# A change to a kernel

A Trainium2 kernel in raw Bass. Each change is traced through the code before it is run; then its result is given, and at the end why.

## The inputs

From the reference program:

~~~python
D_MODEL = 1024
BATCH = 1
SEQ = 256
DEPTH = 4
N_MIXERS = 3
N_A = (DEPTH + 2) // 3
N_B = (DEPTH + 1) // 3
N_C = DEPTH // 3
BLOCK = 128
N_META = 16
PAD = BLOCK - N_META
NEG = -1e30
DEEPNORM_ALPHA = (2.0 * DEPTH) ** 0.25
DEEPNORM_BETA = (8.0 * DEPTH) ** -0.25
LN_EPS = 1e-5
RMS_EPS = 1e-6
FOX_HEADS = 16
FOX_HEAD_DIM = 64
FOX_GATE_BIAS = 4.0
SWA_Q_HEADS = 16
SWA_KV_HEADS = 2
SWA_HEAD_DIM = 64
WINDOW = 128
ROPE_THETA = 500000.0
ROPE_DIM = SWA_HEAD_DIM // 4
MLA_HEADS = 16
MLA_Q_LORA = 384
MLA_KV_LORA = 256
MLA_NOPE = 64
MLA_ROPE = 32
MLA_V = 64
MLA_ROPE_THETA = 10000.0
D_FF = 2816
CONV_W = 3
kernel_name = "hybrid_fox_swa_mla_convffn_trunk"
~~~

The reference program's inputs, by name, type and shape:

~~~text
x: float32 [1, 256, 1024]
meta_tokens: float32 [16, 1024]
ln1_g: float32 [4, 1024]
ln1_b: float32 [4, 1024]
ln2_g: float32 [4, 1024]
ln2_b: float32 [4, 1024]
fox_w_in: float32 [2, 1024, 3088]
fox_b_f: float32 [2, 16]
fox_w_o: float32 [2, 1024, 1024]
swa_w_in: float32 [1, 1024, 1280]
swa_sinks: float32 [1, 16]
swa_w_o: float32 [1, 1024, 1024]
mla_w_a: float32 [1, 1024, 672]
mla_g_q: float32 [1, 384]
mla_g_kv: float32 [1, 256]
mla_w_uq: float32 [1, 384, 1536]
mla_w_ukv: float32 [1, 256, 2048]
mla_w_o: float32 [1, 1024, 1024]
ffn_w_in: float32 [4, 1024, 5632]
ffn_conv_w: float32 [4, 3, 5632]
ffn_conv_b: float32 [4, 5632]
ffn_w_out: float32 [4, 2816, 1024]
~~~

## The kernel

This version passes the check below. Parts that the changes do not touch are left out, as marked.

~~~python
from contextlib import ExitStack
import numpy as np
import concourse.bass as bass
from concourse import mybir
F32 = mybir.dt.float32
F32R = mybir.dt.float32r
ALU = mybir.AluOpType
ACT = mybir.ActivationFunctionType
P = 128
D = 1024
DC = D // P
SEQ = 256
N_META = 16
# ... lines 14 to 19 left out
HEADS = 16
HD = 64
ROPE_DIM = HD // 4
WINDOW = 128
Q_LORA, KV_LORA, MLA_ROPE = 384, 256, 32
# ... lines 25 to 32 left out
AHEAD = RING - 1
BANKS = 4
X_PARTS = 2
ROW = 320
PAIRS = HEADS // 2
CHUNKS = ((0, N_META), (N_META, N_META + P), (N_META + P, T))
SCOL = (0, 16, 160, 432)
SW = SCOL[3]
PCOL = (0, P, 3 * P)
# ... lines 42 to 45 left out
K_ROWS = {"fox": HD + 1, "swa": HD, "mla": HD + MLA_ROPE}
SCALE = {"fox": HD ** -0.5, "swa": HD ** -0.5, "mla": (HD + MLA_ROPE) ** -0.5}
class Stage:
    def __init__(self, name, panels, units, body=None, banks=BANKS):
        self.name, self.panels, self.units, self.banks = name, panels, units, banks
        self.body = body or len(panels)
        self.turns = len(panels) // self.body
        self.body_units = units // self.turns
    def new_units(self, j):
        before = {u for p in self.panels[:j] for u, _, _ in p}
# ... lines 56 to 68 stand in the diff
    return Stage(name, [[(3 * j + u, t, k) for u, t, k in one] for j in range(DC)], 3 * DC, 4)
# ... lines 70 to 76 stand in the diff
    u = p = 0
    layers = []
    for kind in KINDS:
        stages = {}
        for s in MIXER[kind] + FFN:
            stages[s.name] = (s, u, p)
            u += s.units
            p += len(s.panels)
        layers.append(stages)
    return layers, u, p
LAYERS, N_UNITS, _ = plan()
# ... lines 88 to 104 left out
CONST, N_CONST = const_columns()
INITS = 7
def build_program(nc, x, weights, consts, out):
    with ExitStack() as ctx:
        def sb(name, shape, dt=F32):
            return ctx.enter_context(nc.sbuf_tensor(name, shape, dt))
        def sem(name):
            return ctx.enter_context(nc.semaphore(name))
# ... lines 113 to 117 left out
        with nc.sbuf_tensor("keys", [P, HEADS, T], F32) as keys:
            pass
        hid2 = sb("hid2", [P, 2, FC - FA, ROW], F32R)[:, :, :, 0:T]
        queries = sb("queries", [P, HEADS, T])
        q_rope = sb("q_rope", [P, 4, T])
# ... lines 123 to 134 left out
        gated = sb("gated", [P, T])
# ... lines 136 to 139 left out
        ps = ctx.enter_context(nc.psum_tensor("ps", [P, 8, 512], F32))
# ... lines 141 to 153 left out
        panel_done, bank_free = sem("panel_done"), sem("bank_free")
# ... lines 155 to 161 left out
        taken, scored, masked, negated = sem("taken"), sem("scored"), sem("masked"), sem("negated")
# ... lines 163 to 165 left out
        v_turned, v_copied = sem("v_turned"), sem("v_copied")
        ones_row, decay_moved = sem("ones_row"), sem("decay_moved")
        gate_done, gate_act, decay_done = sem("gate_done"), sem("gate_act"), sem("decay_done")
        swapped, roped, rope_key = sem("swapped"), sem("roped"), sem("rope_key")
# ... lines 170 to 174 left out
        dve_own, act_own, pool_own = sem("dve_own"), sem("act_own"), sem("pool_own")
        class Own:
# ... lines 177 to 188 left out
            def link(self, ins):
                ins.then_inc(self.s, 1)
                self.k += 1
                value = self.i * self.per + (self.off + self.k) if self.looping else self.base + self.k
                self.eng.wait_ge(self.s, value)
        def bank(p, n=BANKS):
            return ps[:, p % n, 0:T]
# ... lines 196 to 205 left out
        def turns(eng, n, emit, first=0):
# ... lines 207 to 213 left out
        def _(sp):
# ... lines 215 to 236 left out
        def _(pe):
            def panel(s, u0, p0, i, j, rhs, ready, t0):
                pn = i * s.body + (p0 + j)
                b = bank(p0 + j, s.banks)[:, t0:T]
                if not (isinstance(pn, int) and pn < s.banks):
                    pe.wait_ge(bank_free, pn - (s.banks - 1))
                tiles = s.panels[j]
                new = set(s.new_units(j))
                for n, (u, t, k) in enumerate(tiles):
                    un = i * s.body_units + (u0 + u)
                    first = u in new
                    if first:
                        pe.wait_ge(lo_ready, un + 1)
                        new.discard(u)
                    if ready is not None and j == 0 and isinstance(i, int) and i == 0:
                        ready(k)
                    slot = (u0 + u) % RING
                    whi, wlo = w_hi[slot][:, t * P:(t + 1) * P], w_lo[slot][:, t * P:(t + 1) * P]
                    xhi, xlo = (x_part[:, t0:T] for x_part in rhs(k))
                    m = pe.matmul(b, whi, xhi, start=n == 0, stop=False)
                    if first and not (isinstance(un, int) and un == 0):
                        m.then_inc(w_used, 1)
                    pe.matmul(b, whi, xlo, start=False, stop=False)
                    m = pe.matmul(b, wlo, xhi, start=False, stop=n == len(tiles) - 1)
                m.then_inc(panel_done, 1)
            def leading_panels(s, u0, p0, rhs, ready, count, t0):
                for k in range(DC):
                    ready(k)
                    for j in range(count):
                        b, slot = bank(p0 + j)[:, t0:T], (u0 + j) % RING
                        if k == 0:
                            if p0 + j >= BANKS:
                                pe.wait_ge(bank_free, p0 + j - (BANKS - 1))
# ... lines 270 to 277 left out
                        if k == DC - 1:
                            m.then_inc(panel_done, 1)
            def gemm(layer, name, rhs, ready=None, after=None, lead=0, straight=False):
                s, u0, p0 = LAYERS[layer][name]
                t0 = LAST_FROM.get(name, 0) if layer == DEPTH - 1 else 0
                def turn(i):
                    for j in range(s.body):
                        if isinstance(i, int) and i == 0 and j < lead:
                            if j == 0:
                                leading_panels(s, u0, p0, rhs, ready, lead, t0)
                        else:
                            panel(s, u0, p0, i, j, rhs, ready, t0)
                        if after is not None:
                            after(i, j)
                if straight:
                    for i in range(s.turns):
                        turn(i)
                elif lead:
                    turn(0)
                    turns(pe, s.turns, turn, first=1)
                else:
                    turns(pe, s.turns, turn)
# ... lines 300 to 303 left out
            def from_latent(first):
                return lambda k: (hid_hi[:, LAT + first + k, :], hid_lo[:, LAT + first + k, :])
            def from_hidden(k):
                return hidden(0, k), hidden(1, k)
            def norm_ready(n):
                return lambda k: pe.wait_ge(h_ready, 8 * n + k + 1)
            n_v = [0]
            def turn_value(m, where):
                b = ps[:, where]
                for ch in (2, 0, 1):
                    a, e = ch * P, min(T, (ch + 1) * P)
                    t = pe.transpose(b[0:e - a, ch * P:(ch + 1) * P], v_t(m)[:, a:e], ident)
# ... lines 316 to 333 stand in the diff
                if hn >= 2:
                    pe.wait_ge(pt_copied, h0 + hn - 1)
                b, pr = ps[:, 4 + hn % 2], probs[:, hn % 4]
                def one(col, ch, key, keys_n=P):
                    q = CHUNKS[ch][1] - CHUNKS[ch][0]
                    c0 = PCOL[ch] + key
                    return pe.transpose(b[0:keys_n, col:col + q], pr[0:q, c0:c0 + keys_n], ident[0:q, 0:q])
                one(PT1 + TAIL - P, 1, P)
                one(PTW - P, 2, 2 * P, TAIL)
                one(0, 0, 0)
                one(N_META, 1, 0)
                one(N_META + P, 2, 0)
                one(PT1 + TAIL, 2, P).then_inc(transposed, 1)
            def mix(a, kind, m):
                pe.wait_ge(pt_copied, HEADS * a + 2 * m + 2)
                pe.wait_ge(o_split, PAIRS * a + m)
                for n, (t, lo, c0) in enumerate(((0, 0, 0), (1, P, PT1), (2, 2 * P, PT2))):
                    for s in range(2):
                        hn = 2 * m + s
                        col = (hn // 8 if kind == "swa" else hn) * HD
                        ins = pe.matmul(ps[HD * s:HD * s + HD, 6, lo:T], v_tok[:, t, col:col + HD],
                                        probs_t[:, s, c0:c0 + T - lo], start=n == 0, stop=n == 2)
                ins.then_inc(mixed, 1)
            def output(n, stage, rhs, ready=None, lead=0):
                p0 = LAYERS[n // 2][stage][2]
                def after(i, j):
                    if (i, j) == (0, lead or 1):
                        pe.wait_ge(bank_free, p0 + 1)
                        pe.matmul(ps[:, 5, 0:T], ones, h[:, 0, :], start=True, stop=True).then_inc(shift_sum, 1)
# ... lines 363 to 368 left out
                pe.wait_ge(bank_free, p0 + 8)
                pe.matmul(ps[:, 5, 0:T], ones, h[:, 7, :], start=False, stop=True).then_inc(mean_done, 1)
                pe.wait_ge(squared, 8 * n + 8)
                pe.matmul(ps[:, 6, 0:T], ones, squares[:, 1, :], start=False, stop=True).then_inc(sq_mean_done, 1)
                if n < 2 * DEPTH - 1:
                    slot = LAYERS[(n + 1) // 2][NEXT[n]][1] % RING
                    pe.wait_ge(hi_ready, LAYERS[(n + 1) // 2][NEXT[n]][1] + 1)
# ... lines 376 to 378 left out
            n_swap = [0]
            n_fox = 0
            for a, kind in enumerate(KINDS):
                nr = norm_ready(2 * a)
                if kind == "fox":
                    pv, (sq, uq, pq) = LAYERS[a]["v"][2], LAYERS[a]["qk"]
                    def value(m):
                        pe.wait_ge(bank_free, pv + m + 1)
                        if m >= 2:
                            pe.wait_ge(v_copied, n_v[0] + m - 1)
# ... lines 389 to 403 left out
                    def pair_panel(j):
                        if j % 2 == 0 and j >= 2:
                            pe.wait_ge(taken, HEADS * n_fox + j)
                        panel(sq, uq, pq, 0, j, from_h, None, 0)
                    for m in range(PAIRS + 1):
# ... lines 409 to 411 left out
                        if m:
                            pe.wait_ge(taken, HEADS * n_fox + 2 * m)
                            pe.wait_ge(bank_free, pq + 2 * m)
# ... lines 415 to 421 left out
                        if m == 2:
                            pe.wait_ge(v_copied, n_v[0])
# ... lines 424 to 430 left out
                    n_fox += 1
                elif kind == "swa":
                    perm = c("perm_swa")
                    gemm(a, "vk", from_h, nr, lead=2)
                    sq, uq, pq = LAYERS[a]["q"]
                    pv = LAYERS[a]["vk"][2]
                    def swap(src, done):
                        pe.wait_ge(bank_free, done)
# ... lines 439 to 451 stand in the diff
                            turn(a, 2 * m - 6)
                            turn(a, 2 * m - 5)
                        if 1 <= m <= PAIRS:
                            swap(queries[:, m - 1, :], pq + m)
# ... lines 456 to 461 stand in the diff
                    n_v[0] += 1
# ... lines 463 to 469 stand in the diff
                            pe.wait_ge(lat_sq, k + 1)
                            pe.matmul(ps[:, 5 if k < 3 else 6, 0:T], ones, y[:, k % 4, :],
                                      start=k in (0, 3), stop=k in (2, 4)).then_inc(lat_sum, 1)
                    def swap(src, done):
                        pe.wait_ge(bank_free, done)
                        pe.wait_ge(roped, n_swap[0])
                        pe.matmul(ps[:, 7, 0:T], perm, src, start=True, stop=True).then_inc(swapped, 1)
                        n_swap[0] += 1
# ... lines 478 to 519 stand in the diff
                    if k == 0:
                        pe.wait_ge(masked, HEADS * (a + 1))
                        pe.wait_ge(bank_free, LAYERS[a]["o"][2])
                    if k == 2:
                        turn(a, HEADS - 2)
                        turn(a, HEADS - 1)
                    if k == 5:
                        mix(a, kind, PAIRS - 1)
                    pe.wait_ge(o_split, PAIRS * a + k + 1)
# ... lines 529 to 532 left out
        def _(act):
            own = Own(act, act_own)
# ... lines 535 to 540 left out
            def units_of(layer, name, i, j):
                s, u0, _ = LAYERS[layer][name]
                for u in s.new_units(j):
                    first = u0 + u + AHEAD
# ... lines 545 to 549 left out
            def gemm(layer, name, evac=None, links=0, straight=False):
                s, _, p0 = LAYERS[layer][name]
                def turn(i):
                    own.turn(i, links)
                    for j in range(s.body):
                        for u in units_of(layer, name, i, j):
                            split_hi(u)
                        if evac is not None:
                            evac(i, j, i * s.body + (p0 + j))
                if straight:
                    for i in range(s.turns):
                        turn(i)
                else:
                    turns(act, s.turns, turn)
                own.turned(s.turns)
            n_v = [0]
            def copy_value(m, where):
                act.wait_ge(v_turned, n_v[0] + m + 1)
                b = ps[:, where]
                act.activation(v_tok[0:16, 2, m * P:(m + 1) * P], b[0:16, 2 * P:3 * P], ACT.Copy)
                act.activation(v_tok[:, 0:2, m * P:(m + 1) * P],
                               b[:, 0:2 * P].rearrange("p (c n) -> p c n", c=2), ACT.Copy).then_inc(v_copied, 1)
            def exps(a, kind, hn):
                h0, s = HEADS * a, hn % 2
                act.wait_ge(negated, h0 + hn + 1)
                if hn >= 4:
                    act.wait_ge(transposed, h0 + hn - 3)
                if kind == "swa":
                    a0, _ = CONST["sinks"]
                    act.activation(sink_exp[:, s, :], stats[:, s, 1, :], ACT.Exp, bias=cst[:, a0 + hn:a0 + hn + 1])
                for ch, (lo, hi) in enumerate(CHUNKS):
                    r = hi - lo
                    ins = act.activation(probs[0:r, hn % 4, PCOL[ch]:PCOL[ch] + hi],
                                         scores[0:r, s, SCOL[ch]:SCOL[ch + 1]], ACT.Exp,
                                         bias=stats[0:r, s, 1, ch:ch + 1],
                                         accum_out=stats[0:r, s, 2, ch:ch + 1])
                ins.then_inc(exped, 1)
            def copy_turned(a, hn):
                s = hn % 2
                act.wait_ge(transposed, HEADS * a + hn + 1)
# ... lines 590 to 597 left out
            def split_panel(a, name, j):
                for u in units_of(a, name, 0, j):
                    split_hi(u)
# ... lines 601 to 610 left out
            def output(n, stage):
                def after(i, j, pn):
# ... lines 613 to 645 left out
            for a, kind in enumerate(KINDS):
                if kind == "fox":
                    pq = LAYERS[a]["qk"][2]
# ... lines 649 to 668 left out
                    def take_q(m):
                        act.wait_ge(panel_done, pq + 2 * m + 1)
# ... lines 671 to 707 left out
                else:
                    pa = LAYERS[a]["a"][2]
                    g0 = CONST["rms_g"][0]
                    def open_latent(k):
                        act.wait_ge(panel_done, pa + k + 1)
                        if k >= 4:
                            act.wait_ge(lat_sum, k - 3)
                        act.activation(y[:, k % 4, :], bank(pa + k), ACT.Square).then_inc(lat_sq, 1)
                        act.activation(hid_hi[:, LAT + k, :], bank(pa + k), ACT.Identity,
                                       scale=cst[:, g0 + k:g0 + k + 1]).then_inc(lat_hi, 1)
                    def latent_root(n):
                        act.wait_ge(lat_sum, (3, 5)[n])
                        over = (SCALE["mla"] ** -2, 1.0)[n]
                        act.activation(squares[:, n, :], ps[:, 5 + n, 0:T], ACT.Sqrt,
                                       scale=float(D) / (Q_LORA, KV_LORA)[n] * over,
                                       bias=eps[:, (3, 1)[n]:(4, 2)[n]]).then_inc(lat_std, 1)
                    def after_a(i, j, pn):
                        if j < 5:
# ... lines 726 to 748 stand in the diff
                copy_turned(a, HEADS - 1)
                out_hi(a, PAIRS - 1)
                output(2 * a, "o")
                pu = LAYERS[a]["up"][2]
                def silu(k, slot):
                    act.wait_ge(bank_free, k * 2 + (pu + 1 - 2 * FC * a))
                    act.activation(y[:, 2 * slot, :], y[:, 2 * slot, :], ACT.Silu).then_inc(silu_done, 1)
                def hidden_hi(k, dst):
                    act.wait_ge(gate_mul, k + 1)
                    act.activation(dst, gated[:], ACT.Copy).then_inc(hid_hi_done, 1)
                def up_turn(least):
                    def turn(i):
                        for j in range(4):
# ... lines 762 to 773 left out
                            act.wait_ge(panel_done, i * 4 + (pu + j + 1))
# ... lines 775 to 784 left out
        def _(pool):
            own = Own(pool, pool_own)
            pool.memset(eps[:, 0:1], LN_EPS).then_inc(init_done, 1)
            pool.memset(eps[:, 1:2], RMS_EPS).then_inc(init_done, 1)
            pool.memset(eps[:, 3:4], RMS_EPS * SCALE["mla"] ** -2).then_inc(init_done, 1)
            for buf, value in ((stats, 1.0), (v_tok, 0.0), (probs_t, 0.0), (probs, 0.0)):
                pool.memset(buf[:], value).then_inc(init_done, 1)
            def norm(n, stage):
                _, _, p0 = LAYERS[n // 2][stage]
                for k in range(1, DC - 1):
                    pool.wait_ge(bank_free, p0 + k + 1)
# ... lines 796 to 820 left out
            for a, kind in enumerate(KINDS):
# ... lines 822 to 829 left out
                elif kind == "mla":
                    pool.wait_ge(affine_done, 8 * 2 * a)
                    pool.wait_ge(key_roped, 1)
                    for j in range(4):
                        ins = pool.tensor_copy(keys[64:96, 4 * j:4 * j + 4, :],
# ... lines 835 to 861 left out
        def _(dve):
            own = Own(dve, dve_own)
            copy = dve.tensor_copy
            def tt(out_, a_, b_, op):
                return dve.tensor_tensor(out_, a_, b_, op)
# ... lines 867 to 869 left out
            def split_units(layer, name, i, j):
                s, u0, _ = LAYERS[layer][name]
                for u in s.new_units(j):
                    first = u0 + u + AHEAD
                    if isinstance(i, int) and i * s.body_units + first >= N_UNITS:
                        continue
                    split_lo(i * s.body_units + first, first % RING)
            def gemm(layer, name, evac, links=0, before=None, straight=False):
                s, _, p0 = LAYERS[layer][name]
                def turn(i):
                    if links is not None:
                        own.turn(i, links)
                    for j in range(s.body):
                        split_units(layer, name, i, j)
                        if before is not None:
                            before(i, j)
                        dve.wait_ge(panel_done, i * s.body + (p0 + j + 1))
                        evac(i, j, bank(p0 + j), i * s.body + (p0 + j))
                if straight:
                    for i in range(s.turns):
                        turn(i)
                else:
                    turns(dve, s.turns, turn)
                if links is not None:
                    own.turned(s.turns)
            def keys_at(n):
                return at(keys, n)[0:64]
            def rope(qn, swap_no, cos, sin, dst, rows=P):
                tt(y[0:rows, 0, :], qn[0:rows], cos[0:rows], ALU.mult)
                dve.wait_ge(swapped, swap_no)
                own.link(tt(y[0:rows, 1, :], ps[0:rows, 7, 0:T], sin[0:rows], ALU.mult))
                return tt(dst, y[0:rows, 0, :], y[0:rows, 1, :], ALU.add)
            def mask_scores(a, kind, hn):
# ... lines 903 to 906 left out
                for ch, (lo, hi) in enumerate(CHUNKS):
                    r, cols = hi - lo, slice(SCOL[ch], SCOL[ch + 1])
                    ins = dve.tensor_tensor_reduce(
# ... lines 910 to 914 left out
                if kind == "swa":
                    a0, _ = CONST["sinks"]
# ... lines 917 to 921 left out
            def normalise(a, kind, hn):
# ... lines 923 to 927 left out
                for ch, (lo, hi) in enumerate(CHUNKS):
                    pr = probs[0:hi - lo, hn % 4, PCOL[ch]:PCOL[ch] + hi]
                    ins = dve.tensor_scalar(pr, pr, rinv[0:hi - lo, s, ch:ch + 1], None, ALU.mult)
# ... lines 931 to 934 left out
            def output(n, stage):
# ... lines 936 to 968 left out
                for k in range(DC):
                    if k >= CENTER_DVE:
                        dve.wait_ge(centered, (DC - CENTER_DVE) * n + k - CENTER_DVE + 1)
                    dve.scalar_tensor_tensor(h[:, k, :], h[:, k, :], ln_par[:, n, 0, k:k + 1], rstd[:],
                                             ALU.mult, ALU.mult).then_inc(rescaled, 1)
# ... lines 974 to 978 left out
            for k in range(DC):
                dve.wait_ge(norm_hi, k + 1)
                tt(h_lo[:, k, :], h[:, k, :], h_hi[:, k, :].bitcast(F32), ALU.subtract).then_inc(h_ready, 1)
            for u in range(1, AHEAD):
                split_lo(u, u)
            n_fox, n_swap, n_v = 0, 0, 0
            for a, kind in enumerate(KINDS):
                if kind == "fox":
                    pq = LAYERS[a]["qk"][2]
                    def decay():
# ... lines 989 to 1002 left out
                        dve.tensor_tensor_scan(mag, zero, lnu, 0.0, ALU.mult, ALU.add).then_inc(decay_done, 1)
                    def take_v(i, j, b, pn):
                        m = i * 4 + j
                        if m >= 4:
                            dve.wait_ge(v_turned, n_v + m - 3)
                        copy(v_t(m), b).then_inc(bank_free, 1)
# ... lines 1009 to 1014 left out
                    def take_k(m):
                        dve.wait_ge(panel_done, pq + 2 * m + 2)
                        b = bank(pq + 2 * m + 1, 2)
                        copy(keys_at(2 * m), b[0:64])
                        copy(keys_at(2 * m + 1), b[64:128]).then_inc(bank_free, 2)
                    for m in range(PAIRS + 1):
# ... lines 1021 to 1027 left out
                        if m < PAIRS:
                            split_units(a, "qk", 0, 2 * m)
                            split_units(a, "qk", 0, 2 * m + 1)
                            take_k(m)
                    n_fox += 1
                elif kind == "swa":
                    cos, sin = c("cos_swa"), c("sin_swa")
                    pq = LAYERS[a]["q"][2]
                    def vk_evac(i, j, b, pn):
                        copy(v_t(1) if j == 0 else q_rope[:, 0, :], b).then_inc(bank_free, 1)
                    gemm(a, "vk", vk_evac)
# ... lines 1039 to 1050 stand in the diff
                        rope(qn, base + m + 1, cos, sin, qn).then_inc(roped, 1)
                    for m in range(PAIRS + 2):
                        if m >= 4:
                            out_lo(a, m - 4)
# ... lines 1055 to 1070 stand in the diff
                    g0 = CONST["rms_g"][0]
                    sq, _, pq = LAYERS[a]["qkv"]
                    def latent_rstd(n):
                        dve.wait_ge(lat_std, n + 1)
                        own.link(dve.reciprocal(squares[:, n, :], squares[:, n, :]))
                    def before_a(i, j):
                        if j == 5:
                            latent_rstd(0)
                    def close_latent(i, j, b, pn):
                        if j == 5:
                            copy(gated[:], b).then_inc(bank_free, 1)
                            return
                        dve.wait_ge(lat_hi, j + 1)
                        dve.scalar_tensor_tensor(hid_lo[:, LAT + j, :], b, cst[:, g0 + j:g0 + j + 1],
                                                 hid_hi[:, LAT + j, :].bitcast(F32), ALU.mult,
                                                 ALU.subtract).then_inc(bank_free, 1)
# ... lines 1087 to 1101 stand in the diff
                            r = slice(32 * t, 32 * t + 32)
                            ins = tt(queries[64:96, 4 * m + t, :], y[r, 0, :], y[r, 1, :], ALU.add)
# ... lines 1104 to 1122 stand in the diff
                            if m >= 4:
                                dve.wait_ge(v_turned, n_v + m - 3)
                            tt(v_t(m), b, kv_rstd, ALU.mult).then_inc(bank_free, 1)
                            return
                        dst, by = ((queries, q_rstd), (keys, kv_rstd))[which]
                        tt(dst[0:64, 2 * m, :], b[0:64], by[0:64], ALU.mult)
                        tt(dst[0:64, 2 * m + 1, :], b[64:128], by[64:128], ALU.mult).then_inc(bank_free, 1)
# ... lines 1130 to 1147 stand in the diff
                output(2 * a, "o")
                def conv(i, j, b, pn):
                    idx = i * 4 + j
                    par = conv_par[:, a]
                    col = (lambda w: par[:, idx, w:w + 1]) if isinstance(idx, int) else \
                        (lambda w: par[:, bass.ds(idx, 1), w])
                    yj = y[:, j, :]
                    dve.wait_ge(conv_begun, i * 4 + (2 * FC * a + j + 1))
                    own.link(dve.scalar_tensor_tensor(yj[:, 1:T], b[:, 0:T - 1], col(1), yj[:, 1:T],
                                                      ALU.mult, ALU.add))
                    dve.scalar_tensor_tensor(yj[:, 2:T], b[:, 0:T - 2], col(0), yj[:, 2:T],
                                             ALU.mult, ALU.add).then_inc(bank_free, 1)
# ... lines 1160 to 1164 left out
def units(w, per_unit=1):
    a = panels(w)
    n, _, kt, _ = a.shape
    a = a.reshape(n // per_unit, per_unit, P, kt, P).transpose(0, 2, 1, 3, 4).reshape(n // per_unit, P, -1)
    full = np.zeros((a.shape[0], P, UNIT), a.dtype)
    full[:, :, :a.shape[2]] = a
    return full
# ... lines 1172 to 1179 left out
def layer_units(a, kind, inp):
    j = a // 3
    if kind == "fox":
        w = inp["fox_w_in"][j]
        qk = np.stack([units(w[:, :D]), units(w[:, D:2 * D])], 1).reshape(2 * DC, P, UNIT)
        mixer = [units(w[:, 2 * D:3 * D]), qk, units(inp["fox_w_o"][j])]
    elif kind == "swa":
        w = inp["swa_w_in"][j]
        kd = 2 * HD
        mixer = [units(m) for m in (w[:, D + kd:], w[:, D:D + kd], w[:, :D], inp["swa_w_o"][j])]
    else:
        wa = inp["mla_w_a"][j]
        wide = np.zeros((D, 6 * P), wa.dtype)
        wide[:, :wa.shape[1]] = wa
        uq = inp["mla_w_uq"][j].reshape(Q_LORA, HEADS, HD + MLA_ROPE)
        ukv = inp["mla_w_ukv"][j].reshape(KV_LORA, HEADS, 2 * HD)
        tiles = np.concatenate([panels(uq[:, :, :HD].reshape(Q_LORA, D)), panels(ukv[:, :, :HD].reshape(KV_LORA, D)),
# ... lines 1197 to 1204 stand in the diff
def rope_tables(dim, theta, period):
    inv = (np.float32(theta) ** (-np.arange(0, dim, 2, dtype=np.float32) / np.float32(dim))).astype(np.float32)
    ang = np.arange(T, dtype=np.float32)[:, None] * inv[None, :]
    cos, sin = np.ones((P, T), np.float32), np.zeros((P, T), np.float32)
    perm = np.zeros((P, P), np.float32)
    half = dim // 2
    for p in range(P):
        d = p % period
        if d < dim:
            cos[p] = np.cos(ang[:, d % half])
# ... lines 1215 to 1221 left out
        for ch, (lo, hi) in enumerate(CHUNKS):
# ... lines 1223 to 1227 left out
def const_block(inp):
    block = np.zeros((P, N_CONST), np.float32)
    def put(name, a, rows=P):
        lo, hi = CONST[name]
# ... lines 1232 to 1234 left out
    for name, args in (("swa", (ROPE_DIM, 500000.0, HD)), ("mla", (MLA_ROPE, 10000.0, MLA_ROPE))):
        cos, sin, perm = rope_tables(*args)
# ... lines 1237 to 1252 left out
def kernel(**inputs):
    import concourse.bacc as bacc
    from concourse.bass_utils import run_bass_kernel_spmd
    inp = {k: np.asarray(v) for k, v in inputs.items()}
# ... lines 1257 to 1264 left out
    args = [nc.dram_tensor(n, a.shape, mybir.dt.from_np(a.dtype), kind="ExternalInput").ap()
# ... lines 1266 to 1270 left out
~~~

## The check

Each version is built for the chip and then run in the instruction-level simulator with its race detector on. The run must end, and the outputs must be finite and agree with the reference within bounds. A version can fail by a data race, a semaphore race, a deadlock, NaN or inf, wrong values, a read of memory that it has not written, or a refusal by the build. The simulator fills memory that was never written with NaN and refuses most reads of bytes that still belong to an earlier tile. The race detector takes semaphore waits and drains, with what follows from them, as order. Queue order serves between TensorE's matmuls and transposes, except in the row-tile case below; on another engine it does not order a compute instruction's write after an earlier compute instruction's read, whatever the distance. It also counts as data races, when nothing orders them, two engines on one PSUM bank and 32-partition quadrant, reads included; two matmuls from different row tiles of one tiling mode into one bank and quadrant; and two Pool instructions in which different Q7 cores both read or both write the same 16 partitions, the cores being counted from each operand's start partition. A wait on an engine's compute instruction covers its earlier compute instructions. Most reads of SBUF or PSUM bytes last written under another tensor's name are refused, padding included.

## Change 1, to the kernel above

~~~diff
--- before.py
+++ after.py
@@ -56,13 +56,18 @@
         return sorted({u for u, _, _ in self.panels[j]} - before)
 def whole(name, n, body=None, banks=BANKS):
     return Stage(name, [[(j, k, k) for k in range(DC)] for j in range(n)], n, body, banks)
-def parts(name, n, kt, per_unit):
-    return Stage(name, [[(j // per_unit, (j % per_unit) * kt + k, k) for k in range(kt)]
-                        for j in range(n)], n // per_unit)
 PAIR_TILES = (Q_LORA // P, KV_LORA // P, KV_LORA // P)
+ROPE_AFTER = 2
+RK = Q_LORA // P
 def latent_pairs(name):
-    one = [[(0, sum(PAIR_TILES[:w]) + k, k) for k in range(PAIR_TILES[w])] for w in range(3)]
-    return Stage(name, [[(m, t, k) for _, t, k in p] for m in range(PAIRS) for p in one], PAIRS, banks=2)
+    one = [[(sum(PAIR_TILES[:w]) + k, k) for k in range(PAIR_TILES[w])] for w in range(3)]
+    rope = [[(r * RK + k, k) for k in range(RK)] for r in range(2)]
+    groups = [rope] + [one] * ROPE_AFTER + [rope] + [one] * (PAIRS - ROPE_AFTER)
+    return Stage(name, [[(u, t, k) for t, k in p] for u, g in enumerate(groups) for p in g], PAIRS + 2, banks=2)
+def pair_panel_at(m):
+    return 3 * m + (2 if m < ROPE_AFTER else 4)
+def rope_panel_at(r):
+    return r if r < 2 else 3 * ROPE_AFTER + r
 DOWN_TILES = (8, 7, 7)
 def down(name):
     one = [(u, t, sum(DOWN_TILES[:u]) + t) for u in range(3) for t in range(DOWN_TILES[u])]
@@ -70,7 +75,7 @@
 MIXER = {
     "fox": [whole("v", 8, 4), whole("qk", 16, banks=2), whole("o", 8, 4)],
     "swa": [whole("vk", 2), whole("q", 8, banks=2), whole("o", 8, 4)],
-    "mla": [whole("a", 6), parts("r", 4, 3, 2), latent_pairs("qkv"), whole("o", 8, 4)],
+    "mla": [whole("a", 6), latent_pairs("qkv"), whole("o", 8, 4)],
 }
 FFN = [whole("up", 2 * FC, 4), down("down")]
 def plan():
@@ -316,18 +321,24 @@
                 t.then_inc(v_turned, 1)
             def score(a, kind, hn):
                 h0, s = HEADS * a, hn % 2
-                if kind == "swa":
-                    r = HD * s
-                    q, key = queries[r:r + HD, hn // 2], keys[r:r + HD, hn // 8]
-                else:
-                    q, key = queries[0:K_ROWS[kind], hn], keys[0:K_ROWS[kind], hn]
+                q, key = queries[0:K_ROWS[kind], hn], keys[0:K_ROWS[kind], hn]
                 if hn >= 2:
                     pe.wait_ge(masked, h0 + hn - 1)
                 for ch, (lo, hi) in enumerate(CHUNKS):
-                    hi_q = max(hi, P) if kind == "swa" else hi
-                    m = pe.matmul(ps[0:hi_q - lo, 2 + s, SCOL[ch]:SCOL[ch + 1]], q[:, lo:hi_q], key[:, 0:hi],
+                    m = pe.matmul(ps[0:hi - lo, 2 + s, SCOL[ch]:SCOL[ch + 1]], q[:, lo:hi], key[:, 0:hi],
                                   start=True, stop=True)
                 m.then_inc(scored, 1)
+            def score_pair(a, m):
+                if m:
+                    pe.wait_ge(masked, HEADS * a + 2 * m)
+                for ch, (lo, hi) in enumerate(CHUNKS):
+                    hi_q = max(hi, P)
+                    for s in range(2):
+                        r = HD * s
+                        ins = pe.matmul(ps[0:hi_q - lo, 2 + s, SCOL[ch]:SCOL[ch + 1]],
+                                        queries[r:r + HD, m, lo:hi_q], keys[r:r + HD, m // 4, 0:hi],
+                                        start=True, stop=True)
+                ins.then_inc(scored, 2)
             def turn(a, hn):
                 h0 = HEADS * a
                 pe.wait_ge(normed, h0 + hn + 1)
@@ -439,13 +450,11 @@
                         pe.wait_ge(roped, n_swap[0])
                         pe.matmul(ps[:, 7, 0:T], perm, src, start=True, stop=True).then_inc(swapped, 1)
                         n_swap[0] += 1
-                    swap(q_rope[:, 0, :], pv + 2)
-                    base = n_swap[0]
+                    base = n_swap[0] + 1
                     for m in range(PAIRS + 2):
                         if m >= 2:
                             pe.wait_ge(roped, base + m - 1)
-                            score(a, kind, 2 * m - 4)
-                            score(a, kind, 2 * m - 3)
+                            score_pair(a, m - 2)
                         if m == 3:
                             pe.wait_ge(v_copied, n_v[0] + 1)
                         if m >= 3:
@@ -456,6 +465,7 @@
                         if m < PAIRS:
                             panel(sq, uq, pq, 0, m, from_h, None, 0)
                         if m == 0:
+                            swap(q_rope[:, 0, :], pv + 2)
                             turn_value(1, 4)
                         if m >= 3:
                             mix(a, kind, m - 3)
@@ -463,7 +473,6 @@
                 else:
                     perm = c("perm_mla")
                     pa = LAYERS[a]["a"][2]
-                    pr = LAYERS[a]["r"][2]
                     sq, uq, pq = LAYERS[a]["qkv"]
                     def sum_squares(ks):
                         for k in ks:
@@ -478,42 +487,64 @@
                     def after_a(i, j):
                         if j == 3:
                             sum_squares(range(3))
-                    def after_r(i, j):
-                        if j == 0:
+                        if j == 5:
                             sum_squares((3, 4))
-                            swap(gated[:], pa + 6)
-                        else:
-                            swap(q_rope[:, j - 1, :], pr + j)
+                    def latent_panel(j, first):
+                        panel(sq, uq, pq, 0, j, from_latent(first), None, 0)
+                    def swap_rope(r):
+                        if r >= 2:
+                            pe.wait_ge(v_copied, n_v[0] + r - 1)
+                        swap(y[:, 2 + r % 2, :], pq + rope_panel_at(r) + 1)
+                    base = n_swap[0]
                     gemm(a, "a", from_h, nr, after=after_a, lead=3)
-                    gemm(a, "r", from_latent(0), lambda k: pe.wait_ge(bank_free, pa + k + 1), after=after_r)
-                    swap(q_rope[:, 3, :], pr + 4)
+                    pe.wait_ge(bank_free, pa + 3)
+                    latent_panel(0, 0)
+                    swap(gated[:], pa + 6)
+                    latent_panel(1, 0)
                     pe.wait_ge(bank_free, pa + 5)
                     for m in range(PAIRS + 1):
+                        p = pair_panel_at(m)
+                        if m == 0:
+                            latent_panel(p, 0)
+                            swap_rope(0)
+                        elif m < PAIRS:
+                            latent_panel(p, 0)
                         if m == 1:
-                            pe.wait_ge(roped, n_swap[0])
+                            pe.wait_ge(roped, base + 2)
                             pe.wait_ge(rope_key, 1)
+                        if m == 3:
+                            pe.wait_ge(roped, base + 3)
+                        if m == 5:
+                            pe.wait_ge(roped, base + 4)
+                        if m == 7:
+                            pe.wait_ge(roped, base + 5)
                         if m:
-                            pe.wait_ge(bank_free, pq + 3 * m - 1)
+                            pe.wait_ge(bank_free, pq + pair_panel_at(m - 1) + 2)
                             score(a, kind, 2 * m - 2)
                             score(a, kind, 2 * m - 1)
-                        if m < PAIRS:
-                            panel(sq, uq, pq, 0, 3 * m, from_latent(0), None, 0)
                         if m >= 2:
                             turn(a, 2 * m - 4)
                             turn(a, 2 * m - 3)
                         if m < PAIRS:
-                            panel(sq, uq, pq, 0, 3 * m + 1, from_latent(3), None, 0)
-                            panel(sq, uq, pq, 0, 3 * m + 2, from_latent(3), None, 0)
+                            latent_panel(p + 1, 3)
+                            latent_panel(p + 2, 3)
+                        if m == 0:
+                            swap_rope(1)
+                        if m == ROPE_AFTER - 1:
+                            latent_panel(rope_panel_at(2), 0)
+                            latent_panel(rope_panel_at(3), 0)
+                        if m == ROPE_AFTER:
+                            swap_rope(2)
+                        if m == ROPE_AFTER + 1:
+                            swap_rope(3)
+                        if m:
+                            pe.wait_ge(bank_free, pq + pair_panel_at(m - 1) + 3)
+                            pe.wait_ge(roped, n_swap[0])
+                            if m >= 2:
+                                pe.wait_ge(v_copied, n_v[0] + m - 1)
+                            turn_value(m - 1, 7)
                         if m >= 2:
-                            pe.wait_ge(v_copied, n_v[0] + m - 1)
                             mix(a, kind, m - 2)
-                        if m < PAIRS:
-                            pe.wait_ge(bank_free, pq + 3 * m + 3)
-                            if m:
-                                pe.wait_ge(v_copied, n_v[0] + m)
-                            else:
-                                pe.wait_ge(roped, n_swap[0])
-                            turn_value(m, 7)
                     n_v[0] += 8
                     pe.wait_ge(v_copied, n_v[0])
                 def o_ready(k):
@@ -726,23 +757,25 @@
                             open_latent(j)
                         if j == 4:
                             latent_root(0)
-                    def after_r(i, j, pn):
-                        if j == 0:
-                            latent_root(1)
                     gemm(a, "a", after_a)
-                    gemm(a, "r", after_r)
+                    split_panel(a, "qkv", 0)
+                    latent_root(1)
                     for m in range(PAIRS + 1):
                         if m >= 3:
                             out_hi(a, m - 3)
+                        if m < PAIRS:
+                            split_panel(a, "qkv", pair_panel_at(m))
                         if m:
                             exps(a, kind, 2 * m - 2)
-                            exps(a, kind, 2 * m - 1)
                         if m >= 2:
                             copy_turned(a, 2 * m - 4)
                             copy_turned(a, 2 * m - 3)
-                        if m < PAIRS:
-                            split_panel(a, "qkv", 3 * m)
-                            copy_value(m, 7)
+                        if m:
+                            exps(a, kind, 2 * m - 1)
+                        if m == ROPE_AFTER - 1:
+                            split_panel(a, "qkv", rope_panel_at(2))
+                        if m:
+                            copy_value(m - 1, 7)
                     n_v[0] += 8
                 out_hi(a, PAIRS - 2)
                 copy_turned(a, HEADS - 2)
@@ -1039,12 +1072,13 @@
                     dve.wait_ge(bank_free, LAYERS[a]["vk"][2] + 2)
                     n_swap += 1
                     n_v += 1
-                    own.link(rope(q_rope[:, 0, :], n_swap, cos, sin, q_rope[:, 0, :]))
-                    for g in range(2):
-                        for r in range(2):
-                            ins = copy(keys[64 * r:64 * r + 64, g, :], q_rope[64 * g:64 * g + 64, 0, :])
-                    ins.then_inc(roped, 1)
                     base = n_swap
+                    def rope_keys():
+                        own.link(rope(q_rope[:, 0, :], base, cos, sin, q_rope[:, 0, :]))
+                        for g in range(2):
+                            for r in range(2):
+                                ins = copy(keys[64 * r:64 * r + 64, g, :], q_rope[64 * g:64 * g + 64, 0, :])
+                        ins.then_inc(roped, 1)
                     def rope_q(m):
                         dve.wait_ge(roped, base + m)
                         qn = queries[:, m, :]
@@ -1055,16 +1089,19 @@
                         if m >= 2:
                             mask_scores(a, kind, 2 * m - 4)
                             mask_scores(a, kind, 2 * m - 3)
+                        if 1 <= m <= PAIRS:
+                            rope_q(m - 1)
+                        if m >= 2:
                             normalise(a, kind, 2 * m - 4)
                             normalise(a, kind, 2 * m - 3)
-                        if 1 <= m <= PAIRS:
-                            rope_q(m - 1)
                         if m < PAIRS:
                             split_units(a, "q", 0, m)
                             dve.wait_ge(panel_done, pq + m + 1)
                             dve.tensor_scalar(queries[:, m, :], bank(pq + m, 2), SCALE["swa"], None,
                                               ALU.mult).then_inc(bank_free, 1)
                             dve.wait_ge(bank_free, pq + m + 1)
+                        if m == 0:
+                            rope_keys()
                     n_swap += 8
                 else:
                     cos, sin = c("cos_mla"), c("sin_mla")
@@ -1087,15 +1124,20 @@
                     q_rstd, kv_rstd = squares[:, 0, :], squares[:, 1, :]
                     gemm(a, "a", close_latent, links=None, before=before_a, straight=True)
                     def rope_key_rows():
+                        dve.wait_ge(bank_free, LAYERS[a]["a"][2] + 6)
                         own.link(tt(scores[0:32, 0, 0:T], gated[0:32, :], cos[0:32], ALU.mult))
                         dve.wait_ge(swapped, base)
                         tt(scores[0:32, 1, 0:T], ps[0:32, 7, 0:T], sin[0:32], ALU.mult).then_inc(roped, 1)
                         dve.wait_ge(roped, base)
                         tt(scores[0:32, 0, 0:T], scores[0:32, 0, 0:T], scores[0:32, 1, 0:T],
                            ALU.add).then_inc(key_roped, 1)
+                    def take_r(m):
+                        dve.wait_ge(panel_done, pq + rope_panel_at(m) + 1)
+                        tt(y[:, 2 + m % 2, :], bank(pq + rope_panel_at(m), 2), q_rstd, ALU.mult).then_inc(bank_free, 1)
                     def rope_r(m):
+                        dve.wait_ge(bank_free, pq + rope_panel_at(m) + 1)
                         dve.wait_ge(roped, base + m)
-                        tt(y[:, 0, :], q_rope[:, m, :], cos, ALU.mult)
+                        tt(y[:, 0, :], y[:, 2 + m % 2, :], cos, ALU.mult)
                         dve.wait_ge(swapped, base + m + 1)
                         own.link(tt(y[:, 1, :], ps[:, 7, 0:T], sin, ALU.mult))
                         for t in range(4):
@@ -1104,19 +1146,13 @@
                         ins.then_inc(roped, 1)
                     n_swap += 1
                     base = n_swap
-                    def r_evac(i, j, b, pn):
-                        tt(q_rope[:, j, :], b, q_rstd, ALU.mult).then_inc(bank_free, 1)
-                        dve.wait_ge(bank_free, pn + 1)
-                        if j == 0:
-                            rope_key_rows()
-                            latent_rstd(1)
-                        else:
-                            rope_r(j - 1)
-                    gemm(a, "r", r_evac, links=None)
-                    rope_r(3)
-                    n_swap += 4
-                    def take(j):
-                        m, which = j // 3, j % 3
+                    split_units(a, "qkv", 0, 0)
+                    take_r(0)
+                    rope_key_rows()
+                    latent_rstd(1)
+                    take_r(1)
+                    def take(m, which):
+                        j = pair_panel_at(m) + which
                         dve.wait_ge(panel_done, pq + j + 1)
                         b = bank(pq + j, 2)
                         if which == 2:
@@ -1130,18 +1166,31 @@
                     for m in range(PAIRS + 1):
                         if m >= 3:
                             out_lo(a, m - 3)
+                        if m < PAIRS:
+                            take(m, 0)
+                        if m == 0:
+                            rope_r(0)
                         if m:
                             mask_scores(a, kind, 2 * m - 2)
                             mask_scores(a, kind, 2 * m - 1)
                         if m < PAIRS:
-                            take(3 * m)
+                            take(m, 1)
+                            split_units(a, "qkv", 0, pair_panel_at(m))
+                            take(m, 2)
+                        if m == 0:
+                            rope_r(1)
+                        if m == ROPE_AFTER - 1:
+                            take_r(2)
+                            split_units(a, "qkv", 0, rope_panel_at(2))
+                            take_r(3)
                         if m:
                             normalise(a, kind, 2 * m - 2)
                             normalise(a, kind, 2 * m - 1)
-                        if m < PAIRS:
-                            split_units(a, "qkv", 0, 3 * m)
-                            take(3 * m + 1)
-                            take(3 * m + 2)
+                        if m == ROPE_AFTER:
+                            rope_r(2)
+                        if m == ROPE_AFTER + 1:
+                            rope_r(3)
+                    n_swap += 4
                     n_v += 8
                 out_lo(a, PAIRS - 2)
                 out_lo(a, PAIRS - 1)
@@ -1197,8 +1246,8 @@
                                 panels(ukv[:, :, HD:].reshape(KV_LORA, D))], 2)
         pairs = np.zeros((PAIRS, P, UNIT), wa.dtype)
         pairs[:, :, :sum(PAIR_TILES) * P] = tiles.reshape(PAIRS, P, -1)
-        mixer = [units(wide), units(uq[:, :, HD:].reshape(Q_LORA, HEADS * MLA_ROPE), 2), pairs,
-                 units(inp["mla_w_o"][j])]
+        rope = units(uq[:, :, HD:].reshape(Q_LORA, HEADS * MLA_ROPE), 2)
+        mixer = [units(wide), rope[:1], pairs[:ROPE_AFTER], rope[1:], pairs[ROPE_AFTER:], units(inp["mla_w_o"][j])]
     up = units(inp["ffn_w_in"][a])
     up = np.stack([up[:FC], up[FC:]], 1).reshape(2 * FC, P, UNIT)
     return mixer + [up, down_units(inp["ffn_w_out"][a])]
~~~

### Trace

1. Hunks in order.
- `parts` goes. `latent_pairs` becomes groups rope, one, one, rope, six ones: 28 panels, 10 units, two banks. New helpers are `pair_panel_at` and `rope_panel_at`.
- MLA loses stage "r".
- PE `score` loses its swa branch; `score_pair` writes banks 2 and 3 and adds 2 to `scored`.
- PE swa: the key swap (bank 7) moves behind panel 0.
- PE mla: rope panels and swaps are interleaved, source `y[:, 2 + r % 2]`, and `turn_value` runs one trip later.
- ACT mla: splits, `exps` and `copy_value` are reordered.
- DVE swa: `rope_keys` moves, and `rope_q` precedes `normalise`.
- DVE mla: `take_r`, `take(m, which)`, `rope_r` from `y`.
- Host: the unit order changes.

2. Do host units and panels agree? Groups give panels 0,1 (unit 0), 2-4 (unit 1), 5-7 (unit 2), 8,9 (unit 3), 10-12 (unit 4) and on to 25-27 (unit 9). `pair_panel_at` gives 2, 5, 10, ..., 25; `rope_panel_at` gives 0, 1, 8, 9. The host list is `rope[:1], pairs[:ROPE_AFTER], rope[1:], pairs[ROPE_AFTER:]`, sizes 1, 2, 1, 6. Tile `r * RK + k` matches the `(per_unit, kt)` layout of `units(..., 2)`. Panel total 4+24 = 28 and unit total 2+8 = 10 are as before, so later bases stand.

3. Banks at the mla start. Panel numbers: fox takes 84, swa 70, so pa = 154 and pq = 160. Panel 160 uses bank 0 and waits `bank_free` 159, past panel 156, the last bank 0 user. Panel 161 waits 160, so all of "a" is evacuated, banks 2 and 3 included, before any score. Each later panel waits for the panel two before it. PE emission is 0, 1, 2, 3, 4, 5, 6, 7, 8, 9, 10..., and DVE takes in that same order, so the counts identify panels.

4. Splits: ACT calls panels 0, 2, 5, 8, 10, ...; DVE calls 0, 2, 5, 8, 10, ... Both orders agree, one per new unit. Bodies of `split_hi` and `split_lo` are left out.

5. Swap counts, b being the count before mla. `swap(gated[:], pa + 6)` waits `roped` b and raises `swapped` to b+1. DVE `base` is b+1; `rope_key_rows` waits `swapped` b+1 and raises `roped` to b+1. `swap_rope(0)` waits `bank_free` pq+1 and `roped` b+1; `rope_r(0)` waits `swapped` b+2 and raises `roped` to b+2. `swap_rope(1)` needs b+2, and `rope_r(1)` gives b+3. PE `base` is b: m=1 waits b+2 (heads 0-3), m=3 b+3 (4-7), m=5 b+4 (8-11), m=7 b+5 (12-15). These are exactly the heads `4 * m + t` each rope writes.

6. Is `y` overwritten too early? `take_r(0)` writes `y[:, 2]` after `panel_done` pq+1, which follows both `sum_squares` calls on PE, so the squares are read. `take_r(2)` at m=1 rewrites `y[:, 2]`: PE's read was met by `swapped` b+2, DVE's own read by `own.link` in `rope_r(0)`. `take_r(3)` rewrites `y[:, 3]`: `swapped` b+3 and the link in `rope_r(1)` cover it. Successive writes to `y[:, 0]` follow `dve.wait_ge(roped, base + m)`. The read-after-write on `y[:, 2]` has `bank_free` pq+panel+1. Each writer stands behind a completed reader.

7. Bank 7 alternates between swaps and values. `turn_value(0, 7)` at m=1 waits `roped` b+3. `swap_rope(2)` at m=2 waits `v_copied` n_v+1; then `turn_value(1, 7)` waits `roped` b+4 and `v_copied` n_v+1. `swap_rope(3)` waits n_v+2; `turn_value(2, 7)` waits b+5. At m=8 value 7 waits n_v+7. Readers are always finished.

8. Are values ready for `mix(m - 2)`? At m=2 `v_copied` n_v+1 was waited in the preceding block, covering pair 0; at m=8 n_v+7 covers pair 6; after the loop n_v+8 covers pair 7. `v_t(m)` at m=4 waits `v_turned` n_v+1, produced at PE trip 1. The definition of `v_t` is left out; swa keeps `v_t(1)` live beside `q_rope[:, 0]` and its rope scratch.

9. Could trip 0 or 1 lock? DVE m=0: take panel 2, `rope_r(0)`, panels 3 and 4, `rope_r(1)`. PE issues panel 2, swap 0, panels 3 and 4, swap 1; panel 4 needs pq+3, given by take 2. PE m=1: panel 5 (needs pq+4), scores 0 and 1 (pq+4, `rope_key`), panels 6 and 7 (pq+5, pq+6), 8 and 9 (pq+7, pq+8), value 0. DVE m=1: panel 5, masks 0 and 1, panels 6, 7, 8, 9, normalise. ACT: split 5, `exps` 0 and 1 after the masks, split 8, `copy_value(0)`. Every wait points back.

10. Trip 2: PE waits for rope 2 before value 1. DVE reaches `rope_r(2)` after normalise 2 and 3, which needs ACT `exps(3)`, placed behind `copy_turned` 0 and 1. PE issued turns 0 and 1 earlier in that trip, from heads normalised in trip 1. The chain closes without value 1. At m=3 `out_hi(0)` needs `mix(0)` from PE trip 2, and `exps(4)` needs `transposed` h0+1, also trip 2. Last trip m=8: `bank_free` pq+27 and pq+28 are met by DVE trip 7.

11. Latent statistics: ACT `latent_root(1)` needs `lat_sum` 5. PE runs `sum_squares((3, 4))` after "a" panel 5, and ACT opened latent 4 before its panel 5 split. `split_panel(a, "qkv", 0)` needs PE in panel 160, which needs `close_latent(4)`. DVE computes the second reciprocal, linked, before any `kv_rstd` use. The bank 6 read precedes `mix`, whose `pt_copied` wait comes from later ACT work.

12. swa: PE panel 0, then the key swap b+1; DVE scales panel 0, then `rope_keys` waits `swapped` base = b+1. `rope_q(0)` waits `roped` base; PE m=1 swaps after the same value; m=2 waits base+1, so keys and pair 0 are ready. With `rope_q` before normalise, PE's swap at trip m stands only behind turns of heads normalised in trip m-1. No loop forms.

13. `score_pair`: are row tiles mixed in one bank? Rows 0-63 always go to bank 2, rows 64-127 to bank 3, so no. The increment of 2 sits on the last matmul; per the Trainium skill page "TensorE: Matmul & The Clock Gate", matmuls complete in program order, so one increment on the last is sound. Reuse waits `masked` HEADS*a+2m, both heads read out. `stats` reuse: `exps(hn + 2)` waits `negated` from a DVE instruction after `normalise(hn)`.

14. Weighing: no fault was found. Scratch users of `y` and `v_t` in unseen lines remain the residue. The riskiest new access is `take_r(2)` rewriting `y[:, 2]` in mid-loop, closed by `dve.wait_ge(swapped, base + m + 1)` and the `own.link` after it. The forecast is a pass.

Verdict before the run: it passes the check (chance of passing: 85 in 100).

### Result

The version passed the check. It also gave the right result on a Trainium2 chip.

## Why change 1 passed

A near version failed with a data race:

~~~text
RaceCondition: Single-core race (core 0)
READ(gated) without proper synchronization with prior op WRITE(gated) which is DVE instruction #1034, but this READ is only synchronized with DVE instructions through #1033.
Prior Instruction I-13191 : DVE TensorCopy wait:S[panel_done]>=160 out=[dt.float32@gated_set:[[272, 128], [1, 272]]] in=[dt.float32@ps_set+1536:[[4096, 128], [1, 272]]]  update:S[bank_free]++1
Current Instruction I-13196 : DVE TensorTensor out=[dt.float32@scores_set:[[864, 32], [1, 272]]] in=[dt.float32@gated_set:[[272, 32], [1, 272]], dt.float32@cst_set+1920:[[3575, 32], [1, 272]]] op=AluOpType.mult  update:S[dve_own]++1
~~~

From that version to this one:

~~~diff
--- before.py
+++ after.py
@@ -1125,4 +1125,5 @@
                     gemm(a, "a", close_latent, links=None, before=before_a, straight=True)
                     def rope_key_rows():
+                        dve.wait_ge(bank_free, LAYERS[a]["a"][2] + 6)
                         own.link(tt(scores[0:32, 0, 0:T], gated[0:32, :], cos[0:32], ALU.mult))
                         dve.wait_ge(swapped, base)
~~~

The easiest place to break was the first read of `gated`. `close_latent` at `j == 5` writes it with `copy(gated[:], b).then_inc(bank_free, 1)`, and DVE's `rope_key_rows` reads it soon after. The old `r_evac` ran `dve.wait_ge(bank_free, pn + 1)` before calling `rope_key_rows()`, which covered the copy. Change 1 removes `r_evac`, and `take_r(0)` waits only for `panel_done`.

PE entered panel 160 after `bank_free` 159, so that wait vouches for DVE's work through `close_latent(4)` only. The copy is #1034. The message's #1033 is likely the reciprocal of `latent_rstd(0)`, which `before_a` issues just before the copy and whose `own.link` DVE has waited for.

The near version's message names this pair: I-13191, the TensorCopy with `panel_done` >= 160, and I-13196, the multiply that reads `gated`. The added `dve.wait_ge(bank_free, LAYERS[a]["a"][2] + 6)` waits for 154 + 6 = 160, the copy's own increment. PE's `swap(gated[:], pa + 6)` has its own wait on that value, but DVE meets `swapped` only after the multiply.

The rule is in the check's text: order comes from waits and drains. The VectorE page agrees that the DRAIN does not make a same-engine read-after-write safe. It also says that one intervening DVE op removed the measured staleness, and `take_r(0)` stands between; the near version on a chip is not run.

The trace in hindsight. The forecast was right, but no step tested DVE's read of `gated` after the copy. Step 1 leaves out the added `bank_free` wait, step 5 follows `rope_key_rows` only through `swapped` and `roped`, and step 14 ranks `y[:, 2]` as the riskiest access. The closing line was thus never cited.

Steps 5 to 7, 9, 10 and 13 close the other main risks: counts, `y` reuse, bank 7, lock order and row tiles.

Step 4, step 8 (`v_t`) and step 11 (what `split_panel` needs) rest partly on left-out lines. The pass settles those doubts for this version.

To carry over. When a change replaces a routine that held a wait between a DVE write and a later DVE read, find for each such read the wait, on the writer's own increment or on that of a later DVE compute instruction, directly or through another engine that had waited for it, or the drain that covers the write. A `panel_done` wait carries only the DVE work that PE knew complete, from its own waits and what follows from them.
